# A change to a kernel

A Trainium2 kernel in raw Bass. Each change is traced through the code before it is run; then its result is given, and at the end why.

## The inputs

From the reference program:

~~~python
D_MODEL = 1024
BATCH = 1
SEQ = 128
DEPTH = 1
DEC_BATCH = 1
DEC_SEQ = 128
PAST_LEN = 128
GRID_W = 64
N_HEADS_A = 8
HEAD_DIM_A = 64
D_A = N_HEADS_A * HEAD_DIM_A
WIN_ROWS = 8
WIN_COLS = 16
Q_COL_BLOCK = 16
K_COL_BLOCK = 2 * WIN_COLS
CTX_Q_BLOCK = 128
D_CONV = 512
CONV_WIDTH = 31
N_HEADS_M = 4
HEAD_DIM_M = 128
D_M = N_HEADS_M * HEAD_DIM_M
N_GATE_M = 4 * N_HEADS_M
CHUNK = 64
N_EXPERTS = 32
TOP_K = 4
D_EXPERT = 1024
SWIGLU_ALPHA = 1.702
SWIGLU_LIMIT = 7.0
MOE_BLOCK = 128
N_IN = 3 * D_A + 2 * D_CONV + 4 * D_M + N_GATE_M + 3 * D_MODEL
GATE_OFF = 3 * D_A + 2 * D_CONV + 4 * D_M
RMS_EPS = 1e-6
LN_EPS = 1e-5
kernel_name = 'hybrid_natten_conformer_mlstm_moe_step'
~~~

The reference program's inputs, by name, type and shape:

~~~text
x_prompt: float32 [1, 128, 1024]
x_sample: float32 [1, 128, 1024]
cache_k: float32 [1, 1, 128, 8, 64]
cache_v: float32 [1, 1, 128, 8, 64]
state_C: float32 [1, 1, 2, 4, 128, 128]
state_n: float32 [1, 1, 2, 4, 128]
state_m: float32 [1, 1, 2, 4]
c: float32 [1, 1024]
c_ctx: float32 [1024]
norm1_g: float32 [1, 1024]
w_mod: float32 [1, 1024, 6144]
b_mod: float32 [1, 6144]
w_in: float32 [1, 1024, 7696]
b_in: float32 [1, 7696]
rpb: float32 [1, 8, 15, 31]
w_dw: float32 [1, 31, 512]
b_dw: float32 [1, 512]
cln_g: float32 [1, 512]
cln_b: float32 [1, 512]
mnorm_g: float32 [1, 512]
w_pa: float32 [1, 512, 1024]
w_pc: float32 [1, 512, 1024]
w_pm: float32 [1, 512, 1024]
w_out: float32 [1, 1024, 1024]
norm2_g: float32 [1, 1024]
w_router: float32 [1, 1024, 32]
b_router: float32 [1, 32]
w_gu: float32 [1, 32, 1024, 2048]
b_gu: float32 [1, 32, 2048]
w_down: float32 [1, 32, 1024, 1024]
b_down: float32 [1, 32, 1024]
final_g: float32 [1024]
~~~

## The kernel

This version passes the check below. Parts that the changes do not touch are left out, as marked.

~~~python
from contextlib import ExitStack
import numpy as np
import concourse.bass as bass
from concourse import mybir
F32 = mybir.dt.float32
I32 = mybir.dt.int32
U32 = mybir.dt.uint32
ALU = mybir.AluOpType
ACT = mybir.ActivationFunctionType
AX = mybir.AxisListType.X
P = 128
D = 1024
KD = D // P
L = 128
TOK = 2 * L
GRID_W = 64
NH, HD = 8, 64
MH = 4
WIN_ROWS, WIN_COLS = 8, 16
RPB_ROWS, RPB_COLS = 2 * WIN_ROWS - 1, 2 * WIN_COLS - 1
CONV_W = 31
PAD = CONV_W // 2
NE, TOPK = 32, 4
SLOTS = 64
MAX_PASS = NE + TOK * TOPK // SLOTS
# ... lines 26 to 31 left out
CHUNK = 4096
RING = 6
# ... lines 34 to 62 left out
T_ALL = T_BEFORE + NE
N_TAB = T_ALL + 1
ACT_BLOCKS = 6
def hybrid_layer(nc, trunk_w, w_gu, w_down, x_t, params, w_gate, b_gate, m_init, k_ctx_t, v_ctx,
                 c_init_t, rpb, w_router, b_router, b_gu, b_down,
                 y_t, k_new_t, v_new_t, c_new, n_new, m_new):
    with ExitStack() as ctx:
# ... lines 70 to 73 left out
        ring = sb("ring", [P, RING, CHUNK])
# ... lines 75 to 79 left out
        rstd = sb("rstd", [P, TOK])
        ident = sb("ident", [P, P])
        ones = sb("ones", [P, P])
        strict = sb("strict", [P, P])
        iota = sb("iota", [P, TOK + 1])
# ... lines 85 to 88 left out
        wgate = sb("wgate", [P, KD, 16])
        bgate = sb("bgate", [MH, 4])
        minit = sb("minit", [MH, 2])
        kctx = sb("kctx", [P, 4, L])
        vctx = sb("vctx", [P, NH * HD])
        cinit = sb("cinit", [P, 2, MH, P + 1])
        abias = sb("abias", [P, NH, L])
# ... lines 96 to 104 left out
        bank = [ctx.enter_context(nc.psum_tensor(f"bank{i}", [P, 512], F32)) for i in range(8)]
        def carve(base, at, shape, parts=P):
# ... lines 107 to 113 left out
        def carve_all(base, what):
            out, at = {}, 0
# ... lines 116 to 134 left out
        mod_rows = [work[:, at:at + 512] for at in (2048, 1536, 2048)]
# ... lines 136 to 138 left out
        c_out = abias[:, :, :].rearrange("p (h e) k -> p h e k", h=MH)
        sm = carve_all(small, [("amax", [NH, 2]), ("aneg", [NH, 2]), ("asum", [NH, 2]), ("arec", [NH, 2]),
                               ("cols", [10, MH]), ("em", [4, MH]), ("wsrc", [MH, 2]), ("den", [4]),
                               ("hsum", [8]), ("hvar", [8]), ("mlast", [2], MH)])
        sig_gate = zblocks("ka", 8)
        mo = carve_all(zf, [("h_tok", [2, D]), ("gath", [512]), ("xg", [4, 2, SLOTS]), ("glu", [512]), ("lin", [512]),
                            ("sig", [512]), ("act", [512]), ("actt", [4, 2, SLOTS]), ("y", [512]),
                            ("selt", [2, 2, L]), ("sel", [2, SLOTS]), ("selz", [2, 3 * SLOTS]), ("esel", [SLOTS], NE)])
        bgu = mf[0:NE, :]
        bdn = abias[0:NE, :, :].rearrange("p a b -> p (a b)")
        rt = carve_all(work, [("lg", [2, NE]), ("top", [2, 8]), ("idxf", [2, 8]), ("ex", [2, TOPK]),
                              ("neg", [2]), ("sum", [2]), ("oh", [2 * TOPK, NE]),
                              ("ohg", [2 * TOPK, NE]), ("picked", [2, NE]), ("posm", [2, NE + 1]),
                              ("gm", [2, NE + 1]), ("cmp", [3], NE), ("np", [1], NE), ("pinc", [1], NE),
                              ("past", [MAX_PASS + 1], NE), ("tabf", [N_TAB], 1), ("brt", [NE], 1), ("brs", [2, NE], 1), ("lt", [TOK]),
                              ("wrs", [2 * KD, NE])])
        wrt = cinit[:, :, :, :].rearrange("p a b c -> p (a b c)")[:, 0:KD * NE].rearrange(
            "p (k e) -> p k e", k=KD)
        idx = sb("idx", [P, 2, 8], U32)
        def pcol(name, i=0, n=1):
            return par[:, PC[name] + i:PC[name] + i + n]
        def per_stream(v):
            return v.rearrange("p k (s t) -> p (k s) t", s=2)
        def over(v, n):
            return v.unsqueeze(2).to_broadcast([v.shape[0], v.shape[1], n])
        chunk_in = [sem(f"chunk_in{i}") for i in range(RING)]
        S = {}
        def S_(names):
            for n in names.split():
                S[n] = sem(n)
        S_("chunk_used x_in par_in gatew_in mrow_in kctx_in vctx_in cinit_in rpb_in bgu_in router_in bdn_in")
        S_("ones_made consts_made pads_made squared ssq var root cond_sig cond_ready mod_summed mod_kept mod_turned "
           "mod_made h_ready bias_turned bias_ready")
        S_("block_made proj_kept gates_summed gates_kept cg_sig glu_done f_abs f_exp f_log rows_ready w_ready "
           "km_scaled cols_turned cols_kept em_ready conv_step conv_sum conv_sq conv_sqsum conv_var conv_root "
           "conv_lin conv_sig yc_ready va_turned va_kept v_turned v_kept")
        S_("scored exp_in exp_done probs_ready probs_turned pt_kept attended att_kept")
# ... lines 176 to 185 stand in the diff
                n[0] += 1
                ins.then_inc(S[name], 1)
                eng.wait_ge(S[name], n[0])
            return link
        def arrived(eng, c):
            eng.wait_ge(chunk_in[c % RING], 16 * (c // RING + 1))
        def expert_slot(j):
            return (N_TRUNK + j) % RING
        def expert_arrived(eng, j, e):
            before = len([c for c in range(N_TRUNK) if c % RING == expert_slot(j)])
# ... lines 196 to 201 stand in the diff
            if u % 4 == 3:
                eng.wait_ge(S["chunk_used"], C_MERGE + 3 * (u // 8) + (u % 8) // 4 + 1)
            else:
                eng.wait_ge(S["gate_made"], 3 * (u // 4) + u % 4 + 1)
# ... lines 206 to 210 left out
        def table(eng, at, lo, hi):
            return eng.value_load(tab[0:1, bass.ds(at, 1)], min_val=lo, max_val=hi)
        block = ctx.enter_context(nc.Block())
        @block.sync
# ... lines 215 to 222 stand in the diff
                    sp.wait_ge(S["chunk_used"], r * RING + (s + 1 - RING))
                    sp.dma_start(ring[:, s, :], trunk_w[bass.ds(r * RING + s, 1)].rearrange(
                        "o p n -> (o p) n")).then_inc(chunk_in[s], 16)
            for c in range(rounds * RING, N_TRUNK):
                sp.wait_ge(S["chunk_used"], c - RING + 1)
                sp.dma_start(ring[:, c % RING, :], trunk_w[c]).then_inc(chunk_in[c % RING], 16)
            def expert_chunk(e, j):
# ... lines 230 to 233 left out
                return w[bass.ds(e, 1), bass.ds(j * n * P, n * P), :].rearrange("o (k p) n -> p (o k) n", p=P)
            def slot(j):
                n = KD // GU_CHUNKS if j < GU_CHUNKS else KD // DN_CHUNKS
                return ring[:, expert_slot(j), :].rearrange("p (k n) -> p k n", k=n)
            for j in range(RING):
                sp.wait_ge(S["chunk_used"], N_TRUNK - RING + j + 1)
                sp.dma_start(slot(j), expert_chunk(0, j)).then_inc(chunk_in[expert_slot(j)], 16)
            sp.wait_ge(S["table_made"], 1)
            with sp.Fori(1, NE) as e:
                before = table(sp, e + T_BEFORE, 1, MAX_PASS)
                for j in range(RING):
                    sp.wait_ge(S["chunk_used"], before * RING + (N_TRUNK - RING + j + 1))
                    sp.dma_start(slot(j), expert_chunk(e, j)).then_inc(chunk_in[expert_slot(j)], 16)
        @block.gpsimd
        def _(pool):
            link = linker(pool, "pool_step")
            link(pool.memset(ident[:, :], 0.0))
            link(pool.affine_select(out=ident[:, :], in_=ident[:, :], compare_op=ALU.not_equal, fill=1.0,
# ... lines 252 to 257 left out
            for r in range(2):
                link(pool.affine_select(out=mirror[:, :], in_=mirror[:, :], compare_op=ALU.not_equal, fill=1.0,
                                        base=-(2 * r * GRID_W + GRID_W - 1), pattern=[[1, P]], channel_multiplier=1))
            link(pool.memset(strict[:, :], 1.0))
            link(pool.affine_select(out=strict[:, :], in_=strict[:, :], compare_op=ALU.is_gt, fill=0.0,
# ... lines 263 to 271 left out
            half = WIN_COLS // 2
            for r in range(2):
                m = amask[r * GRID_W:(r + 1) * GRID_W, :].rearrange("p (r c) -> p r c", r=2)
                low, high = m[:, :, 0:GRID_W - WIN_COLS], m[:, :, WIN_COLS:GRID_W]
                link(pool.affine_select(out=low, in_=low, compare_op=ALU.is_ge, fill=FAR, base=half,
                                        pattern=[[0, 2], [1, GRID_W - WIN_COLS]], channel_multiplier=-1))
                link(pool.affine_select(out=high, in_=high, compare_op=ALU.is_ge, fill=FAR,
                                        base=half - 1 - WIN_COLS,
                                        pattern=[[0, 2], [-1, GRID_W - WIN_COLS]], channel_multiplier=1))
            pool.iota(iota[:, :], pattern=[[1, TOK + 1]], base=0, channel_multiplier=0,
                      allow_small_or_imprecise_dtypes=True).then_inc(S["consts_made"], 1)
        @block.scalar
        def _(act):
# ... lines 285 to 302 stand in the diff
            def square(t):
                func(h[:, 2 * t:2 * t + 2, :], x[:, 2 * t:2 * t + 2, :], ACT.Square).then_inc(S["squared"], 1)
            act.wait_ge(S["x_in"], 16)
# ... lines 306 to 309 left out
            cond_in = pcol("cond", 0, 2 * KD).rearrange("p (k s) -> p k s", k=KD)
            func(cond[:, :, 0:2], cond_in, ACT.Sigmoid).then_inc(S["cond_sig"], 1)
            norm_root(1)
            def keep_mod(g):
# ... lines 314 to 316 left out
                func(mod_rows[g], mod_bank[g][:, :], ACT.Copy).then_inc(S["mod_kept"], 1)
            keep_mod(0)
            def keep_proj(i):
                act.wait_ge(S["chunk_used"], C_PROJ[i] + 1)
                for b in range(4):
                    func(z[:, 4 * i + b, :], bank[2 * (i % 2) + b // 2][:, (b % 2) * TOK:(b % 2 + 1) * TOK],
                         ACT.Identity, bias=pcol("b_in", 4 * i + b)).then_inc(S["proj_kept"], 1)
# ... lines 324 to 328 left out
            act.wait_ge(S["mrow_in"], 32)
            for q in range(4):
                func(gates[:, q, :], bank[6][32 * q:32 * q + MH, 0:TOK], ACT.Identity,
                     bias=bgate[:, q:q + 1]).then_inc(S["gates_kept"], 1)
# ... lines 333 to 337 left out
            for d in range(2):
                func(rows["w"][:, d, :], negm[:, d, L:TOK], ACT.Exp, bias=minit[:, d:d + 1]
# ... lines 340 to 346 left out
            act.dma_start(k_new_t, z[:, Z["ka"]:Z["ka"] + 4, 0:L]).then_inc(S["kv_stored"], 16)
            act.dma_start(v_new_t, z[:, Z["va"]:Z["va"] + 4, 0:L]).then_inc(S["kv_stored"], 16)
            act.wait_ge(S["va_turned"], 1)
            act.wait_ge(S["glu_done"], 1)
            for s in range(2):
                func(va_tok[:, s, :], bank[6 + s][:, :], ACT.Copy).then_inc(S["va_kept"], 1)
# ... lines 353 to 359 left out
            def exponentials(i):
# ... lines 361 to 364 left out
                func(att["p"][:, i % 2, 0:L], b[:, 0:L], ACT.Exp, scale=ATT_SCALE, bias=sm["aneg"][:, i, 0:1],
                     accum_out=sm["asum"][:, i, 0:1]).then_inc(S["exp_done"], 1)
                func(att["p"][:, i % 2, L:3 * L], b[:, L:3 * L], ACT.Exp, scale=ATT_SCALE,
                     bias=sm["aneg"][:, i, 1:2], accum_out=sm["asum"][:, i, 1:2]).then_inc(S["exp_done"], 1)
# ... lines 369 to 375 left out
            func(zblocks("km"), zblocks("km"), ACT.Copy, scale=M_SCALE).then_inc(S["km_scaled"], 1)
# ... lines 377 to 387 left out
            act.wait_ge(S["kv_stored"], 32)
            act.wait_ge(S["attended"], NH)
# ... lines 390 to 398 left out
            func(sm["em"], sm["cols"][:, 4:8, :], ACT.Exp, scale=-1.0).then_inc(S["em_ready"], 1)
            act.wait_ge(S["conv_var"], 1)
            func(rstd[:, :], rstd[:, :], ACT.Sqrt).then_inc(S["conv_root"], 1)
            merge_gate(2)
            act.wait_ge(S["att_kept"], NH // 2)
            act.wait_ge(S["mod_turned"], 3)
            for i in range(MH):
# ... lines 406 to 408 left out
                for q in range(4):
                    func(ml["decay"][:, q, :], bank[4][:, q * L:(q + 1) * L], ACT.Exp,
                         bias=sm["cols"][:, q, i:i + 1]).then_inc(S["decayed"], 1)
# ... lines 412 to 414 left out
                for d in range(2):
                    func(ml["inter"][:, d, 1, :], bank[0][:, d * (P + 1):(d + 1) * (P + 1)], ACT.Copy,
                         scale=sm["cols"][:, 8 + d, i:i + 1]).then_inc(S["inter_kept"], 1)
# ... lines 418 to 423 left out
                func(c_out[:, i, :, :], bank[3][:, 0:2 * P].rearrange("p (a b) -> p a b", a=2), ACT.Copy
                     ).then_inc(S["state_kept"], 1)
                func(n_out[:, i * P:(i + 1) * P], bank[3][0:2, TOK:TOK + P], ACT.Copy).then_inc(S["state_kept"], 1)
# ... lines 427 to 429 left out
            act.dma_start(c_new, c_out).then_inc(S["state_stored"], 16)
            act.dma_start(n_new, n_out).then_inc(S["state_stored"], 16)
            act.dma_start(m_new, sm["mlast"]).then_inc(S["state_stored"], 16)
# ... lines 433 to 435 left out
            func(sm["hvar"], sm["hvar"], ACT.Sqrt).then_inc(S["hm_root"], 1)
# ... lines 437 to 440 left out
            act.wait_ge(S["state_stored"], 48)
            act.dma_start(bdn, b_down).then_inc(S["bdn_in"], 16)
            act.wait_ge(S["hm_ready"], 1)
            func(sm["hvar"], sm["hvar"], ACT.Sqrt)
# ... lines 445 to 447 left out
            act.dma_start(bgu, b_gu).then_inc(S["bgu_in"], 16)
            norm_root(2)
            func(sm["em"], sm["em"], ACT.Exp, scale=-1.0)
            for k in range(ACT_BLOCKS):
                act.wait_ge(S["h2_scaled"], k // 4 + 1)
                for s in range(2):
                    hs = h[:, k, s * L:(s + 1) * L]
# ... lines 455 to 463 stand in the diff
                func(rt["ex"][:, s, :], rt["top"][:, s, 0:TOPK], ACT.Exp, bias=rt["neg"][:, s:s + 1],
                     accum_out=rt["sum"][:, s:s + 1]).then_inc(S["top_exp"], 1)
            def keep(out, in_, name):
                func(out, in_, ACT.Copy).then_inc(S[name], 1)
            def by_half(b):
                return bank[b][:, :].rearrange("p (j h c) -> p j h c", j=4, h=2)
# ... lines 470 to 502 stand in the diff
        def _(dve):
            link = linker(dve, "dve_step")
            def rstd_from(src, count, eps, ready, root, n):
                dve.tensor_scalar(rstd[:, :], src, 1.0 / count, eps, ALU.mult, ALU.add).then_inc(S[ready], 1)
                dve.wait_ge(S[root], n)
                link(dve.reciprocal(rstd[:, :], rstd[:, :]))
            def mod_group(g):
                dve.wait_ge(S["mod_turned"], g + 1)
                made = turn_bank[g][:, :].rearrange("p (j q c) -> p j q c", j=4, q=4)[:, :, :, 0:2]
                to = mod[:, 16 * g:16 * g + 16, :].rearrange("p (q j) s -> p j q s", q=4)
                bias = pcol("b_mod", 16 * g, 16).rearrange("p (q j) -> p j q", q=4)
                for j in range(4):
                    ins = dve.tensor_tensor(to[:, j, :, :], made[:, j, :, :], over(bias[:, j, :], 2), ALU.add)
                    ins.then_inc(S["mod_made"], 1)
                dve.wait_ge(S["mod_made"], 4 * g + 4)
                if g != 1:
                    i = g // 2
                    link(dve.scalar_tensor_tensor(gain[:, i, :, :], mod[:, 24 * i + 8:24 * i + 16, :], 1.0,
                                                  over(pcol(("norm1", "norm2")[i], 0, KD), 2), ALU.add, ALU.mult))
            def first_norm():
                dve.wait_ge(S["ssq"], 1)
                rstd_from(bank[4][:, 0:TOK], D, RMS_EPS, "var", "root", 1)
                link(dve.tensor_tensor(h[:, :, :], x[:, :, :],
                                       rstd[:, :].unsqueeze(1).to_broadcast([P, KD, TOK]), ALU.mult))
# ... lines 527 to 530 left out
            def modulate(which, k, s):
                hs = h[:, k, s * L:(s + 1) * L]
                return dve.tensor_scalar(hs, hs, gain[:, which, k, s:s + 1], mod[:, 24 * which + k, s:s + 1],
                                         ALU.mult, ALU.add)
            dve.memset(ones[:, :], 1.0).then_inc(S["ones_made"], 1)
# ... lines 536 to 539 left out
            dve.tensor_tensor(cond[:, :, 0:2], cond[:, :, 0:2],
                              pcol("cond", 0, 2 * KD).rearrange("p (k s) -> p k s", k=KD), ALU.mult
# ... lines 542 to 544 left out
            for q in range(2):
                dve.scalar_tensor_tensor(abias[:, 4 * q:4 * q + 4, :],
                                         bank[6 + q][:, :].rearrange("p (a b) -> p a b", a=4), 1.0 / ATT_SCALE,
                                         amask[:, :].unsqueeze(1).to_broadcast([P, 4, L]), ALU.mult, ALU.add
# ... lines 549 to 581 left out
            for b in range(4):
                dve.tensor_scalar(accs[b], conv_in(b, 0), pcol("w_dw", b * CONV_W), pcol("b_dw", b),
                                  ALU.mult, ALU.add).then_inc(S["conv_step"], 1)
# ... lines 585 to 628 left out
            for b in range(4):
                dve.tensor_scalar(acc[:, b, :], acc[:, b, :], pcol("cln_g", b), pcol("cln_b", b),
                                  ALU.mult, ALU.add).then_inc(S["conv_lin"] if b == 3 else S["conv_step"], 1)
            mod_group(1)
            mod_group(2)
            def merge(u):
# ... lines 635 to 640 left out
                else:
                    link(dve.tensor_tensor(sg, sg, pr, ALU.mult))
                    dve.tensor_tensor(merged[:, b, :], merged[:, b, :], sg, ALU.add).then_inc(S["merge_read"], 1)
# ... lines 644 to 693 left out
            link(dve.tensor_reduce(sm["hvar"], sq, AX, ALU.add))
            dve.tensor_scalar(sm["hvar"], sm["hvar"], 1.0 / P, LN_EPS, ALU.mult, ALU.add).then_inc(S["hm_var"], 1)
            dve.wait_ge(S["hm_root"], 1)
            link(dve.reciprocal(sm["hvar"], sm["hvar"]))
            dve.tensor_tensor(hv, hv, over(sm["hvar"], P), ALU.mult).then_inc(S["hm_ready"], 1)
            dve.wait_ge(S["hm_turned"], 1)
            dve.wait_ge(S["om_sig"], 1)
            for i in range(MH):
                om = branch_out["m"][:, i, :]
                ins = dve.scalar_tensor_tensor(om, bank[4 + i // 2][:, (i % 2) * TOK:(i % 2 + 1) * TOK],
                                               pcol("mnorm", i), om, ALU.mult, ALU.mult)
# ... lines 705 to 708 left out
            for s in range(2):
                dve.tensor_tensor(rt["wrs"][:, s * KD:(s + 1) * KD, :], wrt, over(gain[:, 1, :, s], NE), ALU.mult
                                  ).then_inc(S["wrs_ready"], 1)
            dve.wait_ge(S["shift_summed"], 1)
            dve.tensor_tensor(rt["brs"], bank[6][0:1, 0:2 * NE].rearrange("p (s e) -> p s e", s=2),
                              rt["brt"].unsqueeze(1).to_broadcast([1, 2, NE]), ALU.add).then_inc(S["brs_ready"], 1)
            dve.memset(rt["gm"], 0.0)
            dve.memset(rt["posm"], 0.0)
            link(dve.memset(mo["selz"], 0.0))
            dve.memset(mo["selt"], 0.0).then_inc(S["selt_kept"], 1)
            dve.memset(mo["y"], 0.0).then_inc(S["y_kept"], 1)
            def add_gated(part, t):
                for k in range(2 * t, 2 * t + 2):
                    for s in range(2):
                        at = (k % 2) * TOK + s * L
                        ins = dve.scalar_tensor_tensor(x[:, k, s * L:(s + 1) * L], bank[4 + t][:, at:at + L],
                                                       mod[:, part + k, s:s + 1], x[:, k, s * L:(s + 1) * L],
                                                       ALU.mult, ALU.add)
# ... lines 727 to 734 left out
            rstd_from(bank[4][:, 0:TOK], D, RMS_EPS, "var", "root", 2)
            dve.wait_ge(S["raw_logits"], 1)
            dve.tensor_tensor(rt["lt"], bank[5][:, 0:TOK], rstd[:, :], ALU.mult).then_inc(S["lt_ready"], 1)
            dve.wait_ge(S["mixed"], 4)
            for half in range(2):
                dve.tensor_tensor(h[:, 4 * half:4 * half + 4, :], x[:, 4 * half:4 * half + 4, :],
# ... lines 741 to 747 stand in the diff
            for s in range(2):
                ins = dve.max_index(idx[:, s, :], rt["top"][:, s, :], rt["lg"][:, s, :])
            link(ins)
            link(dve.tensor_copy(rt["idxf"], idx[:, :, :]))
            for s in range(2):
                ins = dve.tensor_tensor(rt["oh"][:, TOPK * s:TOPK * s + TOPK, :],
                                        iota[:, 0:NE].unsqueeze(1).to_broadcast([P, TOPK, NE]),
                                        over(rt["idxf"][:, s, 0:TOPK], NE), ALU.is_equal)
            link(ins)
            for s in range(2):
                dve.tensor_reduce(rt["picked"][:, s, :], rt["oh"][:, TOPK * s:TOPK * s + TOPK, :].rearrange(
                    "p k e -> p e k"), AX, ALU.add).then_inc(S["picked_made"], 1)
# ... lines 760 to 763 left out
                for s in range(2):
                    ins = modulate(1, k, s)
                ins.then_inc(S["h2_last"], 1)
# ... lines 767 to 773 stand in the diff
                    dve.tensor_scalar(mo["sel"][:, s, :], iota[:, bass.ds(base + 1, SLOTS)],
                                      rt["posm"][:, s, bass.ds(e, 1)], None, ALU.is_equal
                                      ).then_inc(S["sel_ready"], 1)
# ... lines 777 to 788 stand in the diff
            link(dve.reciprocal(rt["sum"], rt["sum"]))
            for s in range(2):
                ins = dve.tensor_scalar(rt["ex"][:, s, :], rt["ex"][:, s, :], rt["sum"][:, s:s + 1], None, ALU.mult)
            link(ins)
            for s in range(2):
                ins = dve.tensor_tensor(rt["ohg"][:, TOPK * s:TOPK * s + TOPK, :],
                                        rt["oh"][:, TOPK * s:TOPK * s + TOPK, :], over(rt["ex"][:, s, :], NE), ALU.mult)
            link(ins)
            for s in range(2):
                ins = dve.tensor_reduce(rt["gm"][:, s, 0:NE], rt["ohg"][:, TOPK * s:TOPK * s + TOPK, :].rearrange(
                    "p k e -> p e k"), AX, ALU.add)
# ... lines 800 to 806 stand in the diff
            dve.tensor_copy(tab[:, :], rt["tabf"]).then_inc(S["table_made"], 1)
            def gate_selected(n, e):
                dve.wait_ge(S["sel_ready"], n * 2 + 2)
                for s in range(2):
                    dve.tensor_scalar(mo["selz"][:, s, SLOTS:2 * SLOTS], mo["sel"][:, s, :],
                                      rt["gm"][:, s, bass.ds(e, 1)], None, ALU.mult).then_inc(S["selg_ready"], 1)
            dve.wait_ge(S["gm_made"], 1)
            gate_selected(0, 0)
            dve.wait_ge(S["table_made"], 1)
            n_pass = table(dve, T_ALL, NE, MAX_PASS)
            STEPS = 2
            with dve.Fori(0, n_pass) as n:
                dve.wait_ge(S["gathered"], n + 1)
# ... lines 820 to 822 left out
                select(e_next, table(dve, n + 1 + T_BASE, 0, TOK - SLOTS))
                dve.wait_ge(S["chunk_used"], n * RING + (N_TRUNK + GU_CHUNKS))
                dve.tensor_scalar(mo["glu"], bank[5][:, :], LIMIT, None, ALU.min).then_inc(S["glu_ready"], 1)
                dve.tensor_scalar(mo["lin"], bank[6][:, :], LIMIT, -LIMIT, ALU.min, ALU.max
                                  ).then_inc(S["dve_pass"], 1)
                dve.wait_ge(S["sig_ready"], n + 1)
                dve.tensor_tensor(mo["sig"], mo["sig"], mo["glu"], ALU.mult).then_inc(S["dve_pass"], 1)
                dve.wait_ge(S["dve_pass"], n * STEPS + STEPS)
                dve.scalar_tensor_tensor(mo["act"], mo["lin"], 1.0, mo["sig"], ALU.add, ALU.mult
# ... lines 832 to 847 stand in the diff
                for k in range(KD):
                    if k % 2 == 0:
                        pe.wait_ge(S["squared"], 4 * (n - 1) + k // 2 + 1)
                    ins = pe.matmul(to, ones[:, :], h[:, k, :], start=k == 0, stop=k == KD - 1)
                ins.then_inc(S["ssq"], 1)
            def trunk_chunk(c, k):
                return ring[:, c % RING, :].rearrange("p (k n) -> p k n", k=k)
            def product(c, b, src, to, h_blocks=False):
                w = trunk_chunk(c, KD)
                for k in range(KD):
                    if h_blocks:
                        pe.wait_ge(S["h_ready"], 2 * k + 2)
                    ins = pe.matmul(to, w[:, k, b * P:(b + 1) * P], src[:, k, :], start=k == 0, stop=k == KD - 1)
                return ins
            def product4(c, src, to):
                arrived(pe, c)
                for b in range(4):
                    ins = product(c, b, src, to(b))
# ... lines 866 to 880 left out
            def mod_turn(g):
                pe.wait_ge(S["mod_kept"], g + 1)
                for j in range(4):
                    ins = pe.transpose(turn_bank[g][:, j * P:(j + 1) * P], mod_rows[g][:, j * P:(j + 1) * P], ident[:, :])
# ... lines 885 to 904 left out
            pe.wait_ge(S["rpb_in"], 64)
# ... lines 906 to 910 left out
            pe.wait_ge(S["gatew_in"], 16)
# ... lines 912 to 952 left out
            def attend(i):
# ... lines 954 to 957 left out
                to = bank[(i // 2) % 2][o:o + HD, :]
# ... lines 959 to 964 left out
            pe.wait_ge(S["kctx_in"], 16)
            pe.wait_ge(S["vctx_in"], 16)
# ... lines 967 to 977 left out
            pe.wait_ge(S["exp_done"], 2 * NH)
            pe.wait_ge(S["pt_kept"], NH)
            pe.wait_ge(S["att_kept"], NH // 2)
# ... lines 981 to 1068 left out
            pe.wait_ge(S["cinit_in"], 16)
# ... lines 1070 to 1091 left out
            for i in range(MH):
                for s in range(2):
                    at = (i % 2) * TOK + s * L
                    ins = pe.transpose(bank[4 + i // 2][:, at:at + L], hm[:, s, i, :], ident[:, :])
# ... lines 1096 to 1123 left out
                    q = k % 4
                    ins = pe.matmul(bank[5][NE * q:NE * (q + 1), s * L:(s + 1) * L], rt["wrs"][:, s * KD + k, :],
                                    x[:, k, s * L:(s + 1) * L], start=k < 4, stop=k >= 4)
            ins.then_inc(S["raw_logits"], 1)
# ... lines 1128 to 1164 stand in the diff
                    for f in range(2):
                        ins = pe.matmul(bank[4][f * SLOTS:(f + 1) * SLOTS, :], mo["sel"][:, s, :],
                                        mo["h_tok"][:, s, f * 512:(f + 1) * 512], start=s == 0, stop=s == 1)
                ins.then_inc(S["gathered"], 1)
            def turn4(to, src, name):
# ... lines 1170 to 1207 stand in the diff
                    for i in range(2):
                        k = 2 * j + i
                        for u in range(2):
                            for f in range(2):
                                at = u * D + f * 512
                                ins = pe.matmul(bank[5 + u][f * SLOTS:(f + 1) * SLOTS, :],
# ... lines 1214 to 1238 stand in the diff
                    expert_arrived(pe, GU_CHUNKS + j, e)
                    w = trunk_chunk(expert_slot(GU_CHUNKS + j), 4)
                    for i in range(4):
                        for f in range(2):
                            ins = pe.matmul(bank[7][f * SLOTS:(f + 1) * SLOTS, :], mo["actt"][:, i, j, :],
                                            w[:, i, f * 512:(f + 1) * 512], start=False, stop=j + i == 4)
# ... lines 1245 to 1253 stand in the diff
                if k % 2:
                    ins.then_inc(S["acc_turned"], 1)
            norm_sum(3, bank[0][:, 0:TOK])
# ... lines 1257 to 1261 left out
def pack(a):
    dA, dC, dM = NH * HD, 4 * P, MH * P
    sizes = [("qa", dA), ("ka", dA), ("va", dA), ("cu", dC), ("cg", dC), ("qm", dM), ("km", dM), ("vm", dM),
             ("om", dM), ("gate", 16), ("ga", D), ("gc", D), ("gm", D)]
    w_in, b_in = a["w_in"][0], a["b_in"][0]
    w, b, at = {}, {}, 0
    for name, n in sizes:
        w[name], b[name] = w_in[:, at:at + n], b_in[at:at + n]
        at += n
# ... lines 1271 to 1277 left out
    for br in BRANCHES:
        trunk += [_chunks(w["g" + br]), _chunks(a["w_p" + br][0], D)]
    trunk.append(_chunks(a["w_out"][0]))
    params = {
        "norm1": _blocks(a["norm1_g"][0]), "norm2": _blocks(a["norm2_g"][0]), "final": _blocks(a["final_g"]),
        "b_mod": _blocks(a["b_mod"][0]),
        "b_in": np.concatenate([_blocks(b[n]) for n in PROJ + ["g" + br for br in BRANCHES]], axis=1),
# ... lines 1285 to 1287 left out
        "cond": np.stack([_blocks(a["c_ctx"]), _blocks(a["c"][0])], axis=2).reshape(P, -1),
    }
    x_all = np.concatenate([a["x_prompt"][0], a["x_sample"][0]], axis=0)
    c_init = np.concatenate([a["state_C"][0, 0].transpose(3, 0, 1, 2), a["state_n"][0, 0].transpose(2, 0, 1)[..., None]],
                            axis=3)
    packed = {
        "trunk_w": np.concatenate(trunk, axis=0),
# ... lines 1295 to 1297 left out
        "params": np.concatenate([params[n] for n, _ in PAR_WIDTHS], axis=1),
# ... lines 1299 to 1332 left out
~~~

## The check

Each version is built for the chip and then run in the instruction-level simulator with its race detector on. The run must end, and the outputs must be finite and agree with the reference within bounds. A version can fail by a data race, a semaphore race, a deadlock, NaN or inf, wrong values, a read of memory that it has not written, or a refusal by the build. The simulator fills memory that was never written with NaN and refuses most reads of bytes that still belong to an earlier tile.

## Change 1, to the kernel above

~~~diff
--- before.py
+++ after.py
@@ -176,10 +176,10 @@
         S_("spread decayed keyed ptm_ready summed inter_made inter_kept kw_ready state_made state_kept ns_made "
            "hm_var hm_root hm_ready hm_turned om_sig ym_ready")
         S_("gate_made merge_made gate_sig merge_read mixed h2_turned h2_kept out_made wrs_ready shift_summed brs_ready zeroed raw_logits lt_ready h2_scaled h2_first h2_last logits_made top_made top_exp picked_made gm_made "
-           "ranked counted np_made before_made past_made tab_summed table_made ")
+           "ranked np_made before_made past_made tab_summed table_made ")
         S_("sel_ready esel_ready selg_ready biased gathered gath_kept xg_turned xg_ready glu_ready sig_ready act_ready "
            "act_turned actt_kept selt_turned selt_kept y_kept scattered acc_kept acc_turned y_ready")
-        S_("dve_step act_step pool_step dve_pass kv_stored state_stored y_stored")
+        S_("acc_copied dve_step act_step pool_step dve_pass kv_stored state_stored y_stored")
         def linker(eng, name):
             n = [0]
             def link(ins):
@@ -196,6 +196,8 @@
             eng.wait_ge(chunk_in[expert_slot(j)], e * 16 + 16 * (before + 1))
         def late_bank(t):
             return bank[2 + t % 2][:, 0:TOK]
+        def turn_h_bank(half, s):
+            return bank[4 + (2 * half + s) % 3]
         def unit_bank(u):
             return bank[1 + u % 2][:, 0:TOK]
         def gate_summed(eng, u):
@@ -215,8 +217,21 @@
         def _(sp):
             sp.dma_start(x[:, :, :], x_t).then_inc(S["x_in"], 16)
             sp.dma_start(par[:, :], params).then_inc(S["par_in"], 16)
-            for c in range(RING):
+            for c in range(RING - 1):
                 sp.dma_start(ring[:, c, :], trunk_w[c]).then_inc(chunk_in[c], 16)
+            sp.dma_start(wgate[:, :, :], w_gate).then_inc(S["gatew_in"], 16)
+            sp.dma_start(bgate[:, :], b_gate).then_inc(S["mrow_in"], 16)
+            sp.dma_start(minit[:, :], m_init).then_inc(S["mrow_in"], 16)
+            for r in range(2):
+                for rk in range(2):
+                    at = (rk - r + WIN_ROWS - 1) * RPB_COLS + WIN_COLS - 1 - (GRID_W - 1)
+                    sp.dma_start(abias[r * GRID_W:(r + 1) * GRID_W, :, rk * GRID_W:(rk + 1) * GRID_W],
+                                  bass.AP(rpb.tensor, at, [[1, GRID_W], [RPB_ROWS * RPB_COLS, NH], [1, GRID_W]])
+                                  ).then_inc(S["rpb_in"], 16)
+            sp.dma_start(kctx[:, :, :], k_ctx_t).then_inc(S["kctx_in"], 16)
+            sp.dma_start(vctx[:, :], v_ctx).then_inc(S["vctx_in"], 16)
+            sp.dma_start(cinit[:, :, :, :], c_init_t).then_inc(S["cinit_in"], 16)
+            sp.dma_start(ring[:, RING - 1, :], trunk_w[RING - 1]).then_inc(chunk_in[RING - 1], 16)
             rounds = N_TRUNK // RING
             with sp.Fori(1, rounds) as r:
                 for s in range(RING):
@@ -285,18 +300,6 @@
             link = linker(act, "act_step")
             def func(out, in_, f, **kw):
                 return act.activation(out, in_, f, **kw)
-            act.dma_start(wgate[:, :, :], w_gate).then_inc(S["gatew_in"], 16)
-            act.dma_start(bgate[:, :], b_gate).then_inc(S["mrow_in"], 16)
-            act.dma_start(minit[:, :], m_init).then_inc(S["mrow_in"], 16)
-            for r in range(2):
-                for rk in range(2):
-                    at = (rk - r + WIN_ROWS - 1) * RPB_COLS + WIN_COLS - 1 - (GRID_W - 1)
-                    act.dma_start(abias[r * GRID_W:(r + 1) * GRID_W, :, rk * GRID_W:(rk + 1) * GRID_W],
-                                  bass.AP(rpb.tensor, at, [[1, GRID_W], [RPB_ROWS * RPB_COLS, NH], [1, GRID_W]])
-                                  ).then_inc(S["rpb_in"], 16)
-            act.dma_start(kctx[:, :, :], k_ctx_t).then_inc(S["kctx_in"], 16)
-            act.dma_start(vctx[:, :], v_ctx).then_inc(S["vctx_in"], 16)
-            act.dma_start(cinit[:, :, :, :], c_init_t).then_inc(S["cinit_in"], 16)
             def norm_root(n):
                 act.wait_ge(S["var"], n)
                 func(rstd[:, :], rstd[:, :], ACT.Sqrt).then_inc(S["root"], 1)
@@ -455,9 +458,9 @@
                     ins = func(hs, hs, ACT.Identity, scale=gain[:, 1, k, s:s + 1], bias=mod[:, 24 + k, s:s + 1])
                 ins.then_inc(S["h2_first"], 1)
             for half in range(2):
-                act.wait_ge(S["h2_turned"], half + 1)
                 for s in range(2):
-                    func(mo["h_tok"][:, s, half * 512:(half + 1) * 512], bank[4 * half + s][:, :], ACT.Copy
+                    act.wait_ge(S["h2_turned"], 2 * half + s + 1)
+                    func(mo["h_tok"][:, s, half * 512:(half + 1) * 512], turn_h_bank(half, s)[:, :], ACT.Copy
                          ).then_inc(S["h2_kept"], 1)
             act.wait_ge(S["top_made"], 1)
             for s in range(2):
@@ -470,33 +473,34 @@
             act.wait_ge(S["gathered"], 1)
             keep(mo["gath"], bank[4][:, :], "gath_kept")
             act.wait_ge(S["xg_turned"], 1)
-            keep(mo["xg"], by_half(6), "xg_ready")
+            keep(mo["xg"], by_half(4), "xg_ready")
             act.wait_ge(S["table_made"], 1)
             n_pass = table(act, T_ALL, NE, MAX_PASS)
             with act.Fori(0, n_pass) as n:
+                act.wait_ge(S["gathered"], n + 2)
+                keep(mo["gath"], bank[4][:, :], "gath_kept")
                 act.wait_ge(S["glu_ready"], n + 1)
                 func(mo["sig"], mo["glu"], ACT.Sigmoid, scale=ALPHA).then_inc(S["sig_ready"], 1)
-                act.wait_ge(S["gathered"], n + 2)
-                keep(mo["gath"], bank[4][:, :], "gath_kept")
+                act.wait_ge(S["xg_turned"], n + 2)
+                keep(mo["xg"], by_half(4), "xg_ready")
                 act.wait_ge(S["act_turned"], n + 1)
                 keep(mo["actt"], by_half(5), "actt_kept")
-                act.wait_ge(S["xg_turned"], n + 2)
-                keep(mo["xg"], by_half(6), "xg_ready")
                 act.wait_ge(S["selt_turned"], n + 1)
-                keep(mo["selt"], bank[4][:, :].rearrange("p (s h t) -> p s h t", s=2, h=2), "selt_kept")
+                keep(mo["selt"], bank[6][:, :].rearrange("p (s h t) -> p s h t", s=2, h=2), "selt_kept")
                 act.wait_ge(S["chunk_used"], n * RING + (N_TRUNK + RING))
                 keep(mo["y"], bank[7][:, :], "y_kept")
-            act.wait_ge(S["scattered"], n_pass + 1)
-            for q in range(4):
-                func(mo["h_tok"][:, q // 2, (q % 2) * 512:(q % 2 + 1) * 512], bank[q][:, :], ACT.Copy
-                     ).then_inc(S["acc_kept"], 1)
+            func(sm["hvar"], sm["hvar"], ACT.Sqrt)
+            for f in range(2):
+                act.wait_ge(S["scattered"], 2 * f + 1)
+                func(mo["h_tok"][:, 0, f * 512:(f + 1) * 512], bank[f][:, :], ACT.Copy).then_inc(S["acc_kept"], 1)
             for t in range(4):
                 act.wait_ge(S["mixed"], 4 + t + 1)
                 square(t)
             norm_root(3)
-            act.wait_ge(S["y_ready"], 1)
-            act.dma_start(y_t, x[:, :, :]).then_inc(S["y_stored"], 16)
-            act.wait_ge(S["y_stored"], 16)
+            for t in range(4):
+                act.wait_ge(S["y_ready"], 2 * t + 2)
+                act.dma_start(y_t[:, 2 * t:2 * t + 2, :], x[:, 2 * t:2 * t + 2, :]).then_inc(S["y_stored"], 16)
+            act.wait_ge(S["y_stored"], 64)
             act.wait_ge(S["kv_stored"], 32)
             act.wait_ge(S["state_stored"], 48)
         @block.vector
@@ -741,7 +745,7 @@
                                   rstd[:, :].unsqueeze(1).to_broadcast([P, 4, TOK]), ALU.mult
                                   ).then_inc(S["h2_scaled"], 1)
             dve.wait_ge(S["logits_made"], 1)
-            link(dve.tensor_copy(rt["lg"], bank[6][:, 0:2 * NE].rearrange("p (a b) -> p a b", a=2)))
+            link(dve.tensor_copy(rt["lg"], bank[7][:, 0:2 * NE].rearrange("p (a b) -> p a b", a=2)))
             for s in range(2):
                 ins = dve.max(rt["top"][:, s, :], rt["lg"][:, s, :])
             link(ins)
@@ -767,7 +771,7 @@
             dve.wait_ge(S["ranked"], 1)
             dve.wait_ge(S["picked_made"], 2)
             link(dve.scalar_tensor_tensor(rt["posm"][:, :, 0:NE],
-                                          bank[6][:, 64:64 + 2 * NE].rearrange("p (a b) -> p a b", a=2), 1.0,
+                                          bank[7][:, 64:64 + 2 * NE].rearrange("p (a b) -> p a b", a=2), 1.0,
                                           rt["picked"], ALU.add, ALU.mult))
             def select(e, base):
                 for s in range(2):
@@ -777,12 +781,11 @@
                 dve.tensor_copy(mo["esel"], ident[0:NE, bass.ds(e, 1)].to_broadcast([NE, SLOTS])
                                 ).then_inc(S["esel_ready"], 1)
             select(0, 0)
-            dve.wait_ge(S["counted"], 1)
-            link(dve.tensor_scalar(rt["cmp"], iota[0:NE, SLOTS:TOK:SLOTS], bank[7][0:NE, 0:1], None, ALU.is_lt))
+            link(dve.tensor_scalar(rt["cmp"], iota[0:NE, SLOTS:TOK:SLOTS], bank[7][0:NE, 128:129], None, ALU.is_lt))
             link(dve.tensor_reduce(rt["np"], rt["cmp"], AX, ALU.add))
             dve.tensor_scalar(rt["np"], rt["np"], 1.0, None, ALU.add).then_inc(S["np_made"], 1)
             dve.wait_ge(S["before_made"], 1)
-            link(dve.tensor_tensor(rt["pinc"], bank[7][0:NE, 1:2], rt["np"], ALU.add))
+            link(dve.tensor_tensor(rt["pinc"], bank[7][0:NE, 129:130], rt["np"], ALU.add))
             dve.tensor_scalar(rt["past"], iota[0:NE, 0:MAX_PASS + 1], rt["pinc"], None, ALU.is_ge
                               ).then_inc(S["past_made"], 1)
             dve.wait_ge(S["top_exp"], 2)
@@ -800,7 +803,7 @@
             ins.then_inc(S["gm_made"], 1)
             dve.wait_ge(S["tab_summed"], 1)
             M1 = MAX_PASS + 1
-            link(dve.tensor_copy(rt["tabf"], bank[7][0:1, 64:64 + N_TAB]))
+            link(dve.tensor_copy(rt["tabf"], bank[7][0:1, 192:192 + N_TAB]))
             base = rt["tabf"][:, T_BASE:T_BASE + M1]
             link(dve.tensor_tensor(base, iota[0:1, 0:M1], base, ALU.subtract))
             link(dve.tensor_scalar(base, base, float(SLOTS), float(TOK - SLOTS), ALU.mult, ALU.min))
@@ -832,16 +835,19 @@
                                          ).then_inc(S["act_ready"], 1)
                 dve.wait_ge(S["selt_turned"], n + 1)
                 gate_selected(n + 1, e_next)
+            for f in range(2):
+                dve.wait_ge(S["scattered"], 2 * f + 2)
+                dve.tensor_copy(mo["h_tok"][:, 1, f * 512:(f + 1) * 512], bank[2 + f][:, :]
+                                ).then_inc(S["acc_copied"], 1)
             for t in range(4):
                 dve.wait_ge(S["acc_turned"], t + 1)
                 add_gated(40, t)
             dve.wait_ge(S["mixed"], 8)
             dve.wait_ge(S["ssq"], 3)
             rstd_from(bank[0][:, 0:TOK], D, RMS_EPS, "var", "root", 3)
-            link(dve.tensor_tensor(x[:, :, :], x[:, :, :], rstd[:, :].unsqueeze(1).to_broadcast([P, KD, TOK]),
-                                   ALU.mult))
-            dve.tensor_tensor(x[:, :, :], x[:, :, :], over(pcol("final", 0, KD), TOK), ALU.mult
-                              ).then_inc(S["y_ready"], 1)
+            for k in range(KD):
+                dve.scalar_tensor_tensor(x[:, k, :], x[:, k, :], pcol("final", k), rstd[:, :], ALU.mult, ALU.mult
+                                         ).then_inc(S["y_ready"], 1)
         @block.tensor
         def _(pe):
             def norm_sum(n, to):
@@ -1128,37 +1134,35 @@
             def clear(q):
                 return pe.matmul(bank[q][:, :], selrow[0:1, 1, :], x[0:1, 0:2, :].rearrange("p a b -> p (a b)"),
                                  start=True, stop=False, skip_group_check=True)
-            clear(2)
-            clear(3)
+            for q in range(4):
+                clear(q)
             pe.wait_ge(S["lt_ready"], 1)
             for s in range(2):
-                to = bank[6][:, s * NE:(s + 1) * NE]
+                to = bank[7][:, s * NE:(s + 1) * NE]
                 pe.matmul(to, rt["lt"][:, s * L:(s + 1) * L], stack[:, :], start=True, stop=False)
                 ins = pe.matmul(to, ones[0:1, :], rt["brs"][:, s, :], start=False, stop=True)
             ins.then_inc(S["logits_made"], 1)
-            def turn_h(half):
+            def turn_h(half, s):
                 for k in range(4 * half, 4 * half + 4):
                     if k < ACT_BLOCKS:
                         pe.wait_ge(S["h2_first"], k + 1)
                     else:
                         pe.wait_ge(S["h2_last"], k - ACT_BLOCKS + 1)
-                    for s in range(2):
-                        ins = pe.transpose(bank[4 * half + s][:, (k % 4) * P:(k % 4 + 1) * P],
-                                           h[:, k, s * L:(s + 1) * L], ident[:, :])
+                    ins = pe.transpose(turn_h_bank(half, s)[:, (k % 4) * P:(k % 4 + 1) * P],
+                                       h[:, k, s * L:(s + 1) * L], ident[:, :])
                 ins.then_inc(S["h2_turned"], 1)
-            turn_h(0)
+            turn_h(0, 0)
+            turn_h(0, 1)
             pe.wait_ge(S["picked_made"], 2)
-            pe.matmul(bank[6][:, 64:64 + NE], strict[:, :], rt["picked"][:, 0, :], start=True, stop=True)
-            pe.matmul(bank[6][:, 64 + NE:64 + 2 * NE], ones[:, :], rt["picked"][:, 0, :], start=True, stop=False)
-            pe.matmul(bank[6][:, 64 + NE:64 + 2 * NE], strict[:, :], rt["picked"][:, 1, :], start=False, stop=True
-                      ).then_inc(S["ranked"], 1)
-            for s in range(2):
-                ins = pe.matmul(bank[7][0:NE, 0:1], rt["picked"][:, s, :], ones[:, 0:1], start=s == 0, stop=s == 1)
-            ins.then_inc(S["counted"], 1)
-            turn_h(1)
-            pe.wait_ge(S["h2_kept"], 2)
-            clear(0)
-            clear(1)
+            pe.matmul(bank[7][:, 64:64 + NE], strict[:, :], rt["picked"][:, 0, :], start=True, stop=True)
+            pe.matmul(bank[7][:, 64 + NE:64 + 2 * NE], ones[:, :], rt["picked"][:, 0, :], start=True, stop=False)
+            pe.matmul(bank[7][:, 64 + NE:64 + 2 * NE], strict[:, :], rt["picked"][:, 1, :], start=False, stop=True)
+            for s in range(2):
+                ins = pe.matmul(bank[7][0:NE, 128:129], rt["picked"][:, s, :], ones[:, 0:1], start=s == 0, stop=s == 1)
+            ins.then_inc(S["ranked"], 1)
+            turn_h(1, 0)
+            pe.wait_ge(S["h2_kept"], 1)
+            turn_h(1, 1)
             def gather(n):
                 pe.wait_ge(S["sel_ready"], n * 2 + 2)
                 for s in range(2):
@@ -1170,38 +1174,37 @@
                 for j in range(4):
                     ins = pe.transpose(bank[to][:, j * P:(j + 1) * P], src[:, j * P:(j + 1) * P], ident[:, :])
                 ins.then_inc(S[name], 1)
-            def scatter():
-                for q in range(4):
-                    ins = pe.matmul(bank[q][:, :], mo["selt"][:, q // 2, q % 2, :], mo["y"], start=False, stop=False,
-                                    skip_group_check=True)
-                ins.then_inc(S["scattered"], 1)
+            def scatter(q):
+                return pe.matmul(bank[q][:, :], mo["selt"][:, q // 2, q % 2, :], mo["y"], start=False, stop=False,
+                                 skip_group_check=True)
             pe.wait_ge(S["np_made"], 1)
-            pe.matmul(bank[7][0:NE, 1:2], strict[0:NE, 0:NE], rt["np"], start=True, stop=True
+            pe.matmul(bank[7][0:NE, 129:130], strict[0:NE, 0:NE], rt["np"], start=True, stop=True
                       ).then_inc(S["before_made"], 1)
             pe.wait_ge(S["h2_kept"], 4)
             gather(0)
             pe.wait_ge(S["past_made"], 1)
             M1 = MAX_PASS + 1
-            row = bank[7][0:1, 64:64 + N_TAB]
+            row = bank[7][0:1, 192:192 + N_TAB]
             pe.matmul(row[:, T_EXP:T_EXP + M1], ones[0:NE, 0:1], rt["past"], start=True, stop=True)
             pe.matmul(row[:, T_BASE:T_BASE + M1], rt["np"], rt["past"], start=True, stop=True)
             pe.matmul(row[:, T_BEFORE:T_BEFORE + NE], rt["np"], strict[0:NE, 0:NE], start=True, stop=True)
             pe.matmul(row[:, T_ALL:T_ALL + 1], rt["np"], ones[0:NE, 0:1], start=True, stop=True
                       ).then_inc(S["tab_summed"], 1)
             pe.wait_ge(S["gath_kept"], 1)
-            turn4(6, mo["gath"], "xg_turned")
+            turn4(4, mo["gath"], "xg_turned")
             pe.wait_ge(S["bgu_in"], 16)
             pe.wait_ge(S["bdn_in"], 16)
             pe.wait_ge(S["table_made"], 1)
             n_pass = table(pe, T_ALL, NE, MAX_PASS)
             with pe.Fori(0, n_pass) as n:
                 e = table(pe, n + T_EXP, 0, NE - 1)
-                pe.wait_ge(S["xg_ready"], n + 1)
                 pe.wait_ge(S["esel_ready"], n + 1)
+                pe.wait_ge(S["selt_kept"], n + 1)
                 for f in range(2):
                     for u in range(2):
-                        ins = pe.matmul(bank[5 + u][f * SLOTS:(f + 1) * SLOTS, :], mo["esel"],
-                                        bgu[:, u * D + f * 512:u * D + (f + 1) * 512], start=True, stop=False)
+                        pe.matmul(bank[5 + u][f * SLOTS:(f + 1) * SLOTS, :], mo["esel"],
+                                  bgu[:, u * D + f * 512:u * D + (f + 1) * 512], start=True, stop=False)
+                pe.wait_ge(S["xg_ready"], n + 1)
                 for j in range(GU_CHUNKS):
                     expert_arrived(pe, j, e)
                     w = trunk_chunk(expert_slot(j), 2)
@@ -1214,25 +1217,29 @@
                                                 mo["xg"][:, k % 4, k // 4, :], w[:, i, at:at + 512],
                                                 start=False, stop=k == KD - 1)
                     ins.then_inc(S["chunk_used"], 1)
-                    if j == 1:
+                    if j == 0:
                         pe.wait_ge(S["y_kept"], n + 1)
                         for f in range(2):
                             ins = pe.matmul(bank[7][f * SLOTS:(f + 1) * SLOTS, :], mo["esel"],
                                             bdn[:, f * 512:(f + 1) * 512], start=True, stop=False)
                         ins.then_inc(S["biased"], 1)
-                pe.wait_ge(S["selt_kept"], n + 1)
-                scatter()
-                gather(n + 1)
+                        scatter(0)
+                    if j == 1:
+                        scatter(1)
+                        scatter(2)
+                    if j == 2:
+                        gather(n + 1)
+                scatter(3)
+                pe.wait_ge(S["gath_kept"], n + 2)
+                turn4(4, mo["gath"], "xg_turned")
                 pe.wait_ge(S["act_ready"], n + 1)
                 turn4(5, mo["act"], "act_turned")
-                pe.wait_ge(S["gath_kept"], n + 2)
-                turn4(6, mo["gath"], "xg_turned")
                 pe.wait_ge(S["selg_ready"], n * 2 + 2)
                 for s in range(2):
                     for f in range(2):
                         at = (1 - f) * SLOTS
                         q = 2 * s + f
-                        ins = pe.transpose(bank[4][:, q * P:(q + 1) * P], mo["selz"][:, s, at:at + P], ident[:, :])
+                        ins = pe.transpose(bank[6][:, q * P:(q + 1) * P], mo["selz"][:, s, at:at + P], ident[:, :])
                 ins.then_inc(S["selt_turned"], 1)
                 pe.wait_ge(S["actt_kept"], n + 1)
                 for j in range(DN_CHUNKS):
@@ -1245,9 +1252,12 @@
                     ins.then_inc(S["chunk_used"], 1)
             pe.wait_ge(S["y_kept"], n_pass + 1)
             pe.wait_ge(S["selt_kept"], n_pass + 1)
-            scatter()
-            pe.wait_ge(S["acc_kept"], 4)
+            for q in (0, 2, 1, 3):
+                scatter(q).then_inc(S["scattered"], 1)
             for k in range(KD):
+                if k % 4 == 0:
+                    pe.wait_ge(S["acc_kept"], k // 4 + 1)
+                    pe.wait_ge(S["acc_copied"], k // 4 + 1)
                 for s in range(2):
                     at = (k % 2) * TOK + s * L
                     ins = pe.transpose(bank[4 + k // 2][:, at:at + L], mo["h_tok"][:, s, k * P:(k + 1) * P], ident[:, :])
~~~

### Trace

1. Hunks in order.
- Semaphores: `counted` removed, `acc_copied` added.
- `turn_h_bank(half, s)` gives banks 4, 5, 6, 4 for (0,0), (0,1), (1,0), (1,1).
- SP takes over the small loads from ACT; ring slot 5 is loaded after them.
- ACT `h_tok` copies: one `h2_turned` wait per copy, new banks.
- ACT expert loop: `xg` read from bank 4, `selt` from bank 6, order changed.
- ACT tail: an extra Sqrt on `sm["hvar"]`, two copies, four `y_t` stores.
- DVE: logits, ranks, counts and table move to bank 7 columns 0, 64, 128, 129, 192; the `counted` wait goes.
- DVE tail: two `h_tok` copies from banks 2, 3; final scale per `k`.
- PE: `clear` of banks 0 to 3 together; `turn_h` split; `scatter(q)` spread through the pass; `scattered` raised only in the tail.

2. Moved loads. The semaphores and totals are unchanged (`rpb_in` 64, `mrow_in` 32), and the printed consumers wait on them. The removed ACT block held no waits. `chunk_in[5]` still gets one 16 in round 0.

3. Router on bank 7. PE writes columns 0:64 and raises `logits_made`; DVE reads them under `link`. The next PE write, columns 64:128, follows `picked_made` 2, which DVE raises after that read. `ranked` now sits on the count matmul at column 128, the last of the group, and the Trainium skill (TensorE: Matmul & The Clock Gate) states that matmuls complete in program order. So the `ranked` wait covers both `posm` and `cmp`. Column 129 is written after `np_made`, which follows both linked reads. The table row follows `past_made`, which follows the linked `pinc` read. `N_TAB` comes from lines left out, so the fit of `192:192 + N_TAB` cannot be summed; `MAX_PASS` is 48, and rows of 49, 49, 32 and 1 give 131, ending at 323.

4. `clear(0)`, `clear(1)` lose `pe.wait_ge(S["h2_kept"], 2)`. That wait guarded the `turn_h` results in banks 0 and 1, which now go to banks 4 and 5. Some earlier readers of banks 0 and 1 are in lines left out.

5. `turn_h` banks. Bank 4: DVE reads it in `rstd_from`, whose `var` and `root` chain precedes `lt_ready`, and PE waits on `lt_ready`. Bank 5: the read is the instruction that raises `lt_ready`. Bank 6: the `brs` read and the later `add_gated` read both precede `rstd_from` and its link on DVE. Second use of bank 4: `pe.wait_ge(S["h2_kept"], 1)` covers ACT's first copy. `gather(0)` follows `h2_kept` 4. A cycle is excluded: `h2_turned` reaches 1 and 2 before the `picked_made` wait, and of ACT's copies 4 needs only the first.

6. Bank 4 in the loop. The sequence is gather(0), ACT `gath` copy, `gath_kept` 1, `turn4(4)`, `xg_turned` 1, ACT `xg` copy, `xg_ready` 1. Pass n waits `xg_ready` n+1 before `gather(n + 1)`, and `gath_kept` n+2 before `turn4(4)`. Is `mo["xg"]` overwritten while gate/up matmuls read it? `xg_turned` n+2 is raised by a transpose behind all of them, so no. `mo["gath"]` is rewritten after `gathered` n+2, which lies behind the previous `turn4`.

7. Banks 5 and 6 at the top of pass n. Bank 5 was last read by ACT for `actt`, and PE waited `actt_kept` n in pass n-1. Bank 6 was read by ACT for `selt`; the new `selt_kept` n+1 wait covers it (DVE's memset gives 1, ACT's pass n-1 copy gives n+1). The `selt` transposes into bank 6 follow `act_ready` n+1, raised after the `dve_pass` wait that covers the `lin` read. Both banks are ordered.

8. Are `selt` and `y` rewritten under the spread scatters? `scatter(3)` is the last reader. `selt_turned` n+1 and `chunk_used` at `n * RING + N_TRUNK + RING` both come from later PE instructions. `scatter(0)` follows `y_kept` n+1. These close.

9. Loop liveness, with RING 6, four gate/up chunks (`k = 2 * j + i` up to 7) and two down chunks. ACT now waits `gathered` n+2 first. `gather(n + 1)` at j = 2 needs `sel_ready` 2n+4, raised by `select(e_next, ...)`, which DVE issues before its `chunk_used` wait. The waits just ahead of that `select` are in lines left out; they presumably include `biased` n+1, now raised at j = 0, earlier than before. No printed cycle appears for n = 0, a middle pass or the last.

10. Tail counts. Order (0, 2, 1, 3) gives `scattered` 1 for bank 0, 2 for bank 2, 3 for bank 1, 4 for bank 3. ACT waits 1 and 3 for banks 0, 1; DVE waits 2 and 4 for banks 2, 3. The mapping `h_tok[:, q // 2, (q % 2) * 512]` is preserved. Transposes k = 0 to 3 need columns 0:512 of both streams: `acc_kept` 1 and `acc_copied` 1. Bank 4 was last read by the `xg` copy of the last pass, ahead of `y_kept` on ACT; banks 6 and 7 are covered by `selt_kept` and `y_kept`. `h_tok` readers (the gathers) precede `scattered`.

11. Output. `y_ready` 2t+2 covers blocks 2t, 2t+1; four stores give 64. The product x·final·rstd equals the old one up to rounding, and `rstd` is linked.

12. The added `func(sm["hvar"], sm["hvar"], ACT.Sqrt)` has no wait and no increment. The passing code already has one unsignalled `func(sm["hvar"], sm["hvar"], ACT.Sqrt)` after `hm_ready`. The new one reads and rewrites what that instruction wrote on the same engine. Its input is sqrt(1/sqrt(var+eps)), positive, so the value is finite. Is the pair ordered? No semaphore names the earlier write directly. The Trainium skill (VectorE: DVE Perf Modes) says a same-engine read-after-write between consecutive ops needs a semaphore or an intervening op. Here many ACT instructions lie between. Their increments are observed again: `y_kept` n is awaited by PE, whose later `chunk_used` is awaited by ACT before the final `keep(mo["y"], ...)`. With the ACT queue strict FIFO, as the Trainium skill (PSUM — Partial Sum Buffer) states, those later completions stand behind the earlier Sqrt. `small` is a separate buffer from `zf` and `work` in the printed carves, and no later reader of `hvar` is printed.

13. Weighing. Every bank reuse traced has a wait, and the counts match. The remaining exposure is the early `clear(0)`/`clear(1)` and the DVE waits in lines left out, plus the unsignalled Sqrt. The riskiest new access is the bias matmul into bank 6 after ACT's `selt` read, closed by `pe.wait_ge(S["selt_kept"], n + 1)`. The forecast is a pass, with a data race as the next most likely outcome.

Verdict before the run: it passes the check (chance of passing: 66 in 100).

### Result

The version passed the check.

## Why change 1 passed

A near version failed with a data race:

~~~text
PsumBankConflict: PSUM bank conflict (core 0): DVE READ(bank7) and the earlier PE WRITE(bank7) both use PSUM bank 7, partitions 0-31, and nothing orders them: the earlier instruction is PE instruction #1017 and engine DVE is only synchronized with PE instructions through #1015.
Prior Instruction I-2722 :  PE Matmult out=[dt.float32@bank7_set+128:[[512, 32], [1, 1]]] in=[dt.float32@ones_set:[[128, 128], [1, 1]], dt.float32@work_set+652:[[2840, 128], [1, 32]]] start_tensor_calc=False stop_tensor_calc=True tile_size=(128, 32) tile_position=(0, 0)  update:S[counted]++1
[cut]
~~~

From that version to this one:

~~~diff
--- before.py
+++ after.py
@@ -177,5 +177,5 @@
            "hm_var hm_root hm_ready hm_turned om_sig ym_ready")
         S_("gate_made merge_made gate_sig merge_read mixed h2_turned h2_kept out_made wrs_ready shift_summed brs_ready zeroed raw_logits lt_ready h2_scaled h2_first h2_last logits_made top_made top_exp picked_made gm_made "
-           "ranked counted np_made before_made past_made tab_summed table_made ")
+           "ranked np_made before_made past_made tab_summed table_made ")
         S_("sel_ready esel_ready selg_ready biased gathered gath_kept xg_turned xg_ready glu_ready sig_ready act_ready "
            "act_turned actt_kept selt_turned selt_kept y_kept scattered acc_kept acc_turned y_ready")
@@ -782,5 +782,4 @@
                                 ).then_inc(S["esel_ready"], 1)
             select(0, 0)
-            dve.wait_ge(S["counted"], 1)
             link(dve.tensor_scalar(rt["cmp"], iota[0:NE, SLOTS:TOK:SLOTS], bank[7][0:NE, 128:129], None, ALU.is_lt))
             link(dve.tensor_reduce(rt["np"], rt["cmp"], AX, ALU.add))
@@ -1158,9 +1157,8 @@
             pe.matmul(bank[7][:, 64:64 + NE], strict[:, :], rt["picked"][:, 0, :], start=True, stop=True)
             pe.matmul(bank[7][:, 64 + NE:64 + 2 * NE], ones[:, :], rt["picked"][:, 0, :], start=True, stop=False)
-            pe.matmul(bank[7][:, 64 + NE:64 + 2 * NE], strict[:, :], rt["picked"][:, 1, :], start=False, stop=True
-                      ).then_inc(S["ranked"], 1)
+            pe.matmul(bank[7][:, 64 + NE:64 + 2 * NE], strict[:, :], rt["picked"][:, 1, :], start=False, stop=True)
             for s in range(2):
                 ins = pe.matmul(bank[7][0:NE, 128:129], rt["picked"][:, s, :], ones[:, 0:1], start=s == 0, stop=s == 1)
-            ins.then_inc(S["counted"], 1)
+            ins.then_inc(S["ranked"], 1)
             turn_h(1, 0)
             pe.wait_ge(S["h2_kept"], 1)
~~~

The change puts the rank sums and the expert counts in one PSUM bank: ranks at `bank[7][:, 64:64 + 2 * NE]`, counts at `bank[7][0:NE, 128:129]`. Before it, ranks were in bank 6 and counts in bank 7, so separate `ranked` and `counted` signals were enough.

The PSUM page cited in step 12 gives the rule, and the message applies it: two engines in one bank and quadrant collide even on disjoint columns.

In the near version `ranked` sat on the third rank matmul, with two count matmuls behind it. The message names the last of them: PE #1017, `bank7_set+128`, `update:S[counted]++1`, while DVE was synchronized only through #1015, two instructions earlier. The DVE read is cut from the message; the only bank 7 read in the printed lines between the `ranked` wait and the `counted` wait is the `rt["posm"]` read of columns 64:128. The shared partitions are 0-31, the 32 that the count matmul writes.

This version holds through `ins.then_inc(S["ranked"], 1)` after the count loop. `dve.wait_ge(S["ranked"], 1)` then covers all five matmuls, since matmuls complete in program order, and the `counted` wait becomes unnecessary. The next PE write to bank 7, column 129, waits on `np_made`, raised behind both linked reads. By the PSUM page, if the near version's two accesses overlapped in time on a chip, they could raise a collision error or give wrong data (not run).

The trace in hindsight. Step 3 decided it, finding `ranked` on the last bank 7 matmul, covering `posm` and `cmp`; it argued by data written and never stated the bank rule.

Steps 3 (table width 131, ending at 323), 4 (some earlier readers of banks 0 and 1) and 9 (four gate/up chunks, the presumed `biased` wait) rested on left-out lines. The pass settles these for the simulator, as it does the unsignalled Sqrt of step 12, whose twin stands in the earlier passing kernel; none of it was run on a chip.

To carry over. When a change moves two matmul results into one PSUM bank, check that the first reader is ordered behind the last matmul writing that bank and quadrant before the read, for instance by a semaphore on that matmul or on a later PE matmul, whichever columns each touches.
